# A change to a kernel

A Trainium2 kernel in raw Bass. Each change is traced through the code before it is run; then its result is given, and at the end why.

## The inputs

From the reference program:

~~~python
D_MODEL = 2048
BATCH = 1
SEQ = 512
DEPTH = 2
DEC_BATCH = 8
DEC_SEQ = 16
PAST_LEN = 128
CHUNK = 64
N_A_LAYERS = DEPTH // 2
N_B_LAYERS = DEPTH - N_A_LAYERS
MIX_WIDTH = (3 * D_MODEL) // 4
MEM_WIDTH = D_MODEL // 4
MEM_HEADS = 4
MEM_HEAD_DIM = MEM_WIDTH // MEM_HEADS
N_MEM = 256
SSM_GROUP = 16
SSM_GROUPS = MIX_WIDTH // SSM_GROUP
SSM_STATE = 64
SB_HEAD_DIM = 128
SB_HEADS = MIX_WIDTH // SB_HEAD_DIM
SB_BLOCK = 128
IN_WIDTH = 2 * MIX_WIDTH + 2 * MEM_WIDTH
OUT_WIDTH = MIX_WIDTH + MEM_WIDTH
EPS = 1e-6
DT_MIN = 1e-3
DT_MAX = 1e-1
kernel_name = 'yoco_s5_stickbreaking_stream_step'
~~~

The reference program's inputs, by name, type and shape:

~~~text
x_prompt: float32 [1, 512, 2048]
x_sample: float32 [8, 16, 2048]
cache_k: float32 [8, 128, 12, 128]
cache_v: float32 [8, 128, 12, 128]
cache_mem_k: float32 [2, 8, 256, 4, 128]
cache_mem_v: float32 [2, 8, 256, 4, 128]
state_ssm: float32 [1, 8, 96, 64, 2]
mem_prompt: float32 [1, 256, 2048]
w_in_a: float32 [1, 2048, 4096]
w_out_a: float32 [1, 2048, 2048]
g_pre_a: float32 [1, 2048]
g_post_a: float32 [1, 2048]
ssm_lam_re: float32 [1, 96, 64]
ssm_lam_im: float32 [1, 96, 64]
ssm_log_dt: float32 [1, 96]
ssm_b_re: float32 [1, 96, 64, 16]
ssm_b_im: float32 [1, 96, 64, 16]
ssm_c_re: float32 [1, 96, 16, 64]
ssm_c_im: float32 [1, 96, 16, 64]
ssm_d: float32 [1, 96, 16]
w_glu: float32 [1, 1536, 1536]
b_glu: float32 [1, 1536]
g_kv: float32 [2048]
w_kv: float32 [2048, 3072]
w_in_b: float32 [1, 2048, 4096]
w_out_b: float32 [1, 2048, 2048]
g_pre_b: float32 [1, 2048]
g_post_b: float32 [1, 2048]
w_mem_k: float32 [2, 2048, 512]
w_mem_v: float32 [2, 2048, 512]
~~~

## The kernel

This version passes the check below. Parts that the changes do not touch are left out, as marked.

~~~python
from contextlib import ExitStack
import math
import concourse.bass as bass
from concourse import mybir
F32 = mybir.dt.float32
F32R = mybir.dt.float32r
I32 = mybir.dt.int32
ALU = mybir.AluOpType
ACT = mybir.ActivationFunctionType
AX = mybir.AxisListType
ds = bass.ds
P = 128
D = 2048
KT = D // P
SEQ, NB, DSEQ = 512, 8, 16
NT = SEQ // P + 1
TOK = NT * P
HALF = TOK // 2
MIX, MEMW = 1536, 512
MIXB = MIX // P
NBLK = (2 * MIX + 2 * MEMW) // P
MH, NM = 4, 256
HEADS = MIX // P
EPS = 1e-6
SCALE = 1.0 / math.sqrt(P)
G, ST, GH = 96, 64, 16
PAIRS = G // 2
STEPS = 8
NC = TOK // STEPS
PC = SEQ // STEPS
JB = 8
# ... lines 32 to 40 stand in the diff
    def __call__(self, ins):
        ins.then_inc(self.sem, 1)
        self.n += 1
        return ins
    def count(self):
        return self.n if self.start is None else self.start[1] * self.start[2] + self.n
    def wait(self):
        self.eng.wait_ge(self.sem, self.count())
    def enter(self, i, per):
        self.start = (self.n, i, per)
    def leave(self, times):
        base, i, per = self.start
        assert self.n - base == per, (self.n - base, per)
        self.n = base + per * times
        self.start = None
def build(nc, io, out, scr):
    with ExitStack() as ctx:
        def sb(name, shape, dt=F32):
            return ctx.enter_context(nc.sbuf_tensor(name, shape, dt))
        def sem(name):
# ... lines 61 to 74 stand in the diff
            views = []
            for shape in shapes:
                n = int(math.prod(shape))
                v = FA[:, at:at + n]
                names = "abcde"[:len(shape)]
                if len(shape) > 1:
                    v = v.rearrange("p (" + " ".join(names) + ") -> p " + " ".join(names),
                                    **{names[k]: shape[k] for k in range(len(shape))})
                views.append(v)
                at += n
            assert at <= FN, at
            return views
        class Phase:
            def __init__(self, name, w, units, kts, cw, gcol, first):
                self.name, self.w, self.kts, self.cw, self.gcol, self.first = name, w, kts, cw, gcol, first
                self.upc = units
        phases = {}
        at = 0
        for name, w, kts, cw, gcol, chunks, upc in (
                ("mem", None, 2, RW, None, 4, 8),
                ("in_a", io["w_in_a"][0], 4, CW, 0, 16, 4),
                ("glu", io["w_glu"][0], 3, CW, None, 6, 4),
                ("out_a", io["w_out_a"][0], 2, RW, None, 4, 8),
                ("kv", io["w_kv"], 2, RW, 16, 6, 8),
                ("in_b", io["w_in_b"][0], 4, CW, 32, 16, 4),
                ("out_b", io["w_out_b"][0], 2, RW, None, 4, 8)):
            phases[name] = Phase(name, w, upc, kts, cw, gcol, at)
            phases[name].chunks = chunks
            at += chunks * upc
        UNITS = at
        TABLE = []
        for ph in phases.values():
# ... lines 107 to 146 stand in the diff
        def ahead(split, eng, ph, U, k):
            if isinstance(U, int):
                if U + LEAD < UNITS:
                    nph, nk = TABLE[U + LEAD]
                    split(eng, nph, U + LEAD, nk)
            else:
                split(eng, ph, U + LEAD, (k + LEAD) % ph.upc)
        def three(pe, acc, wh, wl, xh, xl, first, last):
            pe.matmul(acc, wh, xh, start=first, stop=False)
            pe.matmul(acc, wh, xl, start=False, stop=False)
            return pe.matmul(acc, wl, xh, start=False, stop=last)
        s_memset = sem("constants_set")
        s_vecd, s_vect, s_vec = sem("vector_rows_loaded"), sem("vector_rows_turned"), sem("vectors_ready")
        s_act, s_dve, s_pool = sem("scalar_steps"), sem("vector_steps"), sem("gpsimd_steps")
        s_rowd = [sem(f"row_loaded{k}") for k in range(4)]
        s_memd = sem("memory_rows_loaded")
        s_resd = [sem(f"residual_loaded{k}") for k in range(3)]
        s_row = sem("row_normalised")
        s_xt, s_xh, s_xl = sem("rows_turned"), sem("turned_high"), sem("turned_low")
        s_sq, s_rs = sem("squares_summed"), sem("rstd_ready")
        s_bank = {n: sem(f"bank_full_{n}") for n in phases}
        s_ev = {n: sem(f"bank_emptied_{n}") for n in phases}
        s_st = {n: [sem(f"stage_stored_{n}{k}") for k in range(2)] for n in ("mem", "in_a", "in_b")}
        s_par, s_parT, s_parE = sem("params_loaded"), sem("params_turned"), sem("params_copied")
        s_zero = sem("zeros_set")
        s_trig, s_sin, s_pw = sem("angles_ready"), sem("sines_ready"), sem("powers_ready")
        ROW, JUNK, ROW_ = place([(2, D), (D,), (2, D)])
        OUTROW, GB, JUNK2, ss4, RES_ = place([(NT, D), (D,), (RW,), (2, NT, 4), (D,)], at=2 * D)
        ROWS_IN = [ROW[:, 0], ROW[:, 1], ROW_[:, 0], ROW_[:, 1]]
        RES = [ROW[:, 0], ROW[:, 1], RES_]
        (U, CR, SR, CTH, W, FS, FO, KDS, BVT, TZ, HPZ, PW, PB, BR, BV, TMP, CP, BB, DT, KA, DTS) = place(
            [(2 * JB, NC), (2, P), (2 * P,), (384,), (2, JB, NC), (2, NB + 1, JB), (2 * P,), (JB, P), (2 * JB * P,),
             (2 * JB, P), (2, 2, JB, NC), (NPW, 2, PAIRS), (NPW, 2, JB), (2, JB, GH), (2, JB, STEPS, GH),
             (JB * (STEPS + 1) * GH,), (2, JB, STEPS + 1, GH), (2, JB, 2, GH), (G,), (6, 2, JB), (2 * JB,)])
        def x_rows(t):
            if t < NT - 1:
                return io["x_prompt"][0, P * t:P * t + P, :].rearrange("(c s) d -> s c d", s=STEPS)
            return io["x_sample"].rearrange("b (k s) d -> s (b k) d", s=STEPS)
        def x_rows_plain(t):
            if t < NT - 1:
                return io["x_prompt"][0, P * t:P * t + P, :]
            return io["x_sample"].rearrange("b i d -> (b i) d")
        VROW = JUNK[:, 0:P]
        PRM = TMP[:, 0:384].rearrange("p (a m) -> p a m", a=3)
        PRL, DRW, PRD = TMP[:, 384:386], TMP[:, 400:416], TMP[:, 512:640]
        CPF = CP.rearrange("p a b c d -> p (a b c d)")
        WV = BVT
        KST = BVT[:, :].rearrange("p (x j c) -> p x j c", x=4, j=JB)
        YS = W[:, :, :, :].rearrange("p r j c -> p (r j) c")
        def CPT(k, n=1):
            return CPF[:, PAIRS * k:PAIRS * (k + n)]
        s_u, s_crd, s_brd = sem("u_loaded"), sem("c_rows_loaded"), sem("b_loaded")
        s_cT, s_cTe = sem("c_turned"), sem("c_copied")
        s_bv, s_cp, s_bb = sem("bv_ready"), sem("cp_ready"), sem("b_blocks_ready")
        s_wvT, s_wve = sem("wv_turned"), sem("wv_copied")
        s_V, s_Ve = sem("v_products"), sem("v_copied")
        s_kd, s_kde, s_kst, s_tz = sem("lags_product"), sem("lags_copied"), sem("lags_stored"), sem("tz_loaded")
        s_hp, s_fs, s_fT, s_fTe, s_fst = sem("states_ready"), sem("finals_ready"), sem("finals_turned"), sem("finals_copied"), sem("finals_stored")
        s_y, s_ye, s_yst = sem("y_products"), sem("y_ready"), sem("y_stored")
        def prime_ssm(pool):
            for k, (s, n) in enumerate(((s_ye, 3), (s_y, 3), (s_wvT, 1), (s_kd, 1), (s_cp, 1), (s_hp, 1), (s_cT, 1),
                         (s_fT, 1), (s_fTe, 1), (s_yst, 128), (s_fst, 32), (s_kst, 16), (s_kde, 1), (s_bb, 1))):
                pool.memset(marks[0:1, k + 1:k + 2], 0.0).then_inc(s, n)
        def ssm_params(dve, mine):
            dve.wait_ge(s_par, 64)
            mine(dve.tensor_copy(PRM[0:48, 2, :].rearrange("j (q p) -> j q p", q=2),
                                 PRL[0:48, :].unsqueeze(2).broadcast_to([48, 2, ST])))
            dve.tensor_copy(PRD[0:G, :].rearrange("g (t h) -> g t h", h=GH),
                            DRW[0:G, :].unsqueeze(1).broadcast_to([G, STEPS, GH])).then_inc(s_parE, 1)
        def ssm_params2(dve, mine):
            def step(ins):
                mine(ins)
                mine.wait()
            ts, tt, stt = dve.tensor_scalar, dve.tensor_tensor, dve.scalar_tensor_tensor
            def nearest(o, x, factor):
                step(ts(o, x, factor, 12582912.0, ALU.mult, ALU.add))
                step(ts(o, o, -12582912.0, None, ALU.add))
            def exp(o, x, k, r):
                step(ts(x, x, -87.0, 88.0, ALU.max, ALU.min))
                nearest(k, x, 1.4426950408889634)
# ... lines 227 to 273 left out
        def complex_product(eng, mine, dst, a, b, t, ready=None):
            tt = eng.tensor_tensor
# ... lines 276 to 305 left out
        def ssm_pool(pool, mine, i):
            pool.wait_ge(s_cT, i + 1)
            pool.wait_ge(s_memset, 1)
            for q in range(2):
                for j, name in enumerate(("ssm_c_re", "ssm_c_im")):
                    src = io[name][0].rearrange("(x j q) h p -> x q j h p", q=2, j=JB)[ds(i, 1), q].rearrange("o j h p -> (o j) h p")
                    pool.dma_start(CR[:, j, q * ST:q * ST + ST], src).then_inc(s_crd, 16)
            src = io["state_ssm"][0].rearrange("b (x j q) p r -> x b j (q p r)", q=2, j=JB)[ds(i, 1)].rearrange("o b j f -> (o b) j f")
            pool.dma_start(SR[0:64, :], src).then_inc(s_crd, 16)
            for j, name in enumerate(("ssm_b_re", "ssm_b_im")):
                src = io[name][0].rearrange("(x j q) p h -> x (q p) j h", q=2, j=JB)[ds(i, 1)].rearrange("o m j h -> (o m) j h")
                pool.dma_start(BR[:, j, :, :], src).then_inc(s_brd, 16)
# ... lines 318 to 344 left out
        def ssm_pe(pe, ph, i):
# ... lines 346 to 363 left out
            def products_v(part):
# ... lines 365 to 369 left out
                for j in range(4):
                    jj = 4 * part + j
                    for r in range(2):
                        c = r * 2 * NC
                        ins = pe.matmul(PS[:, 4 + j, c:c + 2 * NC], WV[:, (r * JB + jj) * P:(r * JB + jj + 1) * P],
                                        U[:, 2 * jj:2 * jj + 2, :].rearrange("p q c -> p (q c)"), start=(r == 0), stop=True,
# ... lines 376 to 388 left out
            def products_y():
                pe.wait_ge(s_tz, i * 128 + 128)
                pe.wait_ge(s_kde, i + 2)
                for g in range(2 * JB):
                    o = PS[:, 4 + g // 6, (g % 6) * NC:(g % 6 + 1) * NC]
                    pe.matmul(o, TZ[:, g, :], U[:, g, :], start=(g % 6 == 0), stop=False, skip_group_check=True)
# ... lines 395 to 414 left out
        def ssm_act(act, mine, i):
            def early():
# ... lines 417 to 419 left out
                act.activation(CTH[:, 0:P], PS[:, 4, 0:P], ACT.Copy)
                act.activation(CTH[:, P:2 * P], PS[:, 4, P:2 * P], ACT.Copy, scale=-1.0)
                act.activation(CTH[:, 2 * P:384], PS[:, 4, 2 * P:384], ACT.Copy).then_inc(s_cTe, 1)
            def second():
# ... lines 424 to 426 left out
                for q in range(2):
                    r = slice(q * ST, q * ST + ST)
                    ins = act.activation(BB[r, :, :, q, :], BV[r, :, :, STEPS - 1, :], ACT.Copy)
# ... lines 430 to 433 left out
                src = scr["in_a"][ds(i * 2, 2)].rearrange("m (g h) (s c) -> s h (m g) c", h=GH, s=STEPS)
                for s in range(STEPS):
                    act.dma_start(U[s * GH:s * GH + GH, :, :], src[s]).then_inc(s_u, 16)
                act.wait_ge(s_wvT, i + 2)
                for x in range(4):
                    act.activation(WV[:, x * 512:(x + 1) * 512], PS[:, 4 + x, :], ACT.Copy).then_inc(s_wve, 1)
            def copy_v():
                for part in range(2):
# ... lines 442 to 444 left out
                    for j in range(4):
                        for q in range(2):
                            r = slice(q * ST, q * ST + ST)
                            ins = act.activation(W[r, :, 4 * part + j, :],
                                                 PS[r, 4 + j, 0:320].rearrange("p (r q c) -> p r q c", r=2, q=2)[:, :, q, :], ACT.Copy)
                    ins.then_inc(s_Ve, 1)
            def lags():
                act.wait_ge(s_kd, i + 2)
                act.wait_ge(s_kst, i * 16 + 16)
                for x in range(2):
                    ins = act.activation(KDS[0:32, 4 * x:4 * x + 4, :],
                                         PS[0:32, 4 + x, :].rearrange("p (j m) -> p j m", j=4), ACT.Copy)
# ... lines 457 to 460 left out
            def spread_lags():
# ... lines 462 to 464 left out
                src = scr["lags"].rearrange("(x g) h m -> x h g m", g=2 * JB)[ds(i, 1)].rearrange("o h g m -> (o h) g m")
                for s in range(STEPS):
                    act.dma_start(TZ[s * GH:s * GH + GH, :, s * GH:P], src[:, :, 0:P - s * GH]).then_inc(s_tz, 16)
            def late():
                act.wait_ge(s_fT, i + 2)
                act.wait_ge(s_fst, i * 32 + 32)
                act.activation(FO[0:72, :].rearrange("b (m r) -> b r m", r=2),
                               PS[0:72, 7, 0:2 * P].rearrange("b (r m) -> b r m", r=2), ACT.Copy).then_inc(s_fTe, 1)
# ... lines 473 to 482 left out
        def ssm_dve(dve, mine, i):
# ... lines 484 to 516 left out
            def fourth():
# ... lines 518 to 551 left out
                dve.tensor_tensor(YS, U[:], DTS[:].unsqueeze(2).broadcast_to([P, 2 * JB, NC]), ALU.mult).then_inc(s_fs, 1)
# ... lines 553 to 561 left out
        GTMP = [FA[:, FN - KT * TOK - TOK:FN - KT * TOK], MPT[:].rearrange("p t h m -> p (t h m)")[:, 0:TOK]]
        MQ, AM = place([(MH, TOK), (MIXB, TOK)], at=FN - KT * TOK)
# ... lines 564 to 576 left out
        SLOT = {(k, b): sl for k, b, sl in ROWS}
# ... lines 578 to 582 left out
        def layer_wait(eng, l, name, count):
            eng.wait_ge(mm[name], l * PER_LAYER[name] + count)
# ... lines 585 to 592 left out
        def mem_copied(eng, l, x):
            layer_wait(eng, l, "high_copied", TURN[x] + 1)
            layer_wait(eng, l, "low_copied", TURN[x] + 1)
        def mem_pe(pe, l, place_):
            for kind, t in [(k, t) for q, k, t in MEM_STEPS if q == place_]:
                if kind in "KP":
# ... lines 599 to 603 left out
                    if kind == "K":
                        layer_wait(pe, l, f"rows{SLOT['K', t]}", 16 * NTH["K", t])
                        src = MROWS[:, SLOT["K", t]]
                        tiles = [[src[:, mt, h * P:h * P + P] for h in range(MH)] for mt in range(2)]
# ... lines 608 to 677 left out
        def mem_act(act, l, unit):
# ... lines 679 to 688 left out
            for kind, t in [(k, t) for q, k, t in MEM_STEPS if q // 4 == unit]:
                if (kind, t) in TURN:
                    layer_wait(act, l, "turned", TURN[kind, t] + 1)
                if kind == "K":
                    if t == 0:
                        layer_wait(act, 0, "q_ordered", 1)
                    act.activation(KTM(t)[:, :, 0:P], tile_of_banks(6), ACT.Copy).then_inc(mm["high_copied"], 1)
                elif kind == "P":
# ... lines 697 to 700 left out
                    act.activation(MPT[:, 0, :, :], tile_of_banks(6), ACT.Copy).then_inc(mm["high_copied"], 1)
                    if t < NT - 2:
                        exps(t + 1)
                elif kind == "s" and t == NB - 1:
                    layer_wait(act, l, "values", NT - 1)
                    act.activation(MPT[:, 0, :, :], tile_of_banks(4), ACT.Copy).then_inc(mm["high_copied"], 1)
# ... lines 707 to 761 left out
        def mem_pool(pool, l, then):
            for n, (kind, b, slot) in enumerate(ROWS):
# ... lines 764 to 768 left out
                last = [y for y in ROWS[:n] if y[2] == slot][-1:]
                if slot >= 3:
# ... lines 771 to 778 left out
                if kind == "K":
                    src = out["mem_k_prompt"][l, 0] if b == 0 else io["cache_mem_k"][l, b - 1]
                else:
                    src = out["mem_v_prompt"][l, 0] if b < 0 else io["cache_mem_v"][l, b]
                pool.dma_start(MROWS[:, slot], src.rearrange("(t p) h d -> p t (h d)", p=P)).then_inc(mm[f"rows{slot}"], 16)
# ... lines 784 to 788 left out
        GB1, = place([(TOK,)], at=FN - KT * TOK - TOK)
# ... lines 790 to 800 left out
        def fill_high(act, first, k):
            xh, xl, e = fill_views(first, k)
            act.activation(xh, e, ACT.Copy).then_inc(s_fh, 1)
# ... lines 804 to 873 left out
        def sb_pool(pool, mine, i):
            for r in range(2):
# ... lines 876 to 887 left out
                for src, ready, done in ((SP_, s_sp, s_spm), (WT, s_w, s_wm)):
                    loop_wait(pool, ready, h * 3 + 3)
                    for x, c in DIAG + [NEW]:
                        v = src[:, x, c:c + P]
# ... lines 892 to 894 left out
                    v = src[:, NEW[0], NEW[1]:NEW[1] + P].rearrange("p (b i) -> p b i", b=NB)
                    pool.affine_select(out=v, in_=v, compare_op=ALU.is_ge, fill=0.0, base=0,
                                       pattern=[[-DSEQ, NB], [0, DSEQ]], channel_multiplier=1).then_inc(done, 1)
        def sb_act(act, i, r):
            h = i * 2 + r
            def turn():
# ... lines 901 to 905 left out
                for x in range(4):
                    n = min(4, 13 - 4 * x)
                    act.wait_ge(s_kt, h * 4 + 5 + x)
                    act.activation(KTB[:, 4 * x:4 * x + n, :], PS[:, 4 + x, 0:n * P].rearrange("p (j m) -> p j m", m=P), ACT.Copy).then_inc(s_kte, 1)
                act.wait_ge(s_q, h * 16 + 16)
                act.activation(QT[:], QR[:], ACT.Copy, scale=SCALE).then_inc(s_qt, 1)
# ... lines 912 to 923 left out
            def output():
                act.wait_ge(s_ost, h * 16 + 16)
                act.wait_ge(s_o, h * 2 + 3)
                act.activation(OS[:, 0:SEQ], PS[:, 7, :], ACT.Copy).then_inc(s_oe, 1)
                act.wait_ge(s_o, h * 2 + 4)
                act.activation(OS[:, SEQ:TOK], PS[:, 4, 0:P], ACT.Copy).then_inc(s_oe, 1)
# ... lines 930 to 950 left out
        def _(sp):
            def src_wide(w, k, kts, c0, cw):
                return w.rearrange("(k p) n -> p k n", p=P)[:, k * kts:(k + 1) * kts, c0:c0 + cw] if isinstance(c0, int) \
# ... lines 954 to 980 left out
        def unit_stationary(pe, ph, U, k, n, between=None):
            pe.wait_ge(s_wl, U + 1)
            pe.wait_ge(s_wh, U + 1)
            wh, wl = wview(WH, k % RING, ph), wview(WL, k % RING, ph)
            for q in range(4):
# ... lines 986 to 988 left out
                if k == 0 and not (isinstance(n, int) and n == 0):
                    pe.wait_ge(s_ev[ph.name], 4 * n - 3 + q)
                for kt in range(ph.kts):
                    last = k == ph.upc - 1 and kt == ph.kts - 1
                    x = (slice(None), k * ph.kts + kt, slice(h * HALF, h * HALF + HALF))
                    w = (slice(None), kt, slice(m * P, m * P + P))
                    ins = three(pe, PS[:, q, 0:HALF], wh[w], wl[w], XH[x], XL[x], k == 0 and kt == 0, last)
# ... lines 996 to 999 left out
        def unit_moving(pe, ph, U, k, n, tiles, fill=None):
            pe.wait_ge(s_wl, U + 1)
            pe.wait_ge(s_wh, U + 1)
            wh, wl = wview(WH, k % RING, ph), wview(WL, k % RING, ph)
            for t in range(tiles):
                if k == 0 and not (isinstance(n, int) and n == 0):
# ... lines 1006 to 1009 left out
                for kt in range(ph.kts):
                    xh, xl = XH[:, k * ph.kts + kt, P * t:P * t + P], XL[:, k * ph.kts + kt, P * t:P * t + P]
                    first, last = k == 0 and kt == 0, k == ph.upc - 1 and kt == ph.kts - 1
                    pe.matmul(PS[:, t, :], xh, wh[:, kt, :], start=first, stop=False)
                    pe.matmul(PS[:, t, :], xh, wl[:, kt, :], start=False, stop=False)
                    ins = pe.matmul(PS[:, t, :], xl, wh[:, kt, :], start=False, stop=last)
# ... lines 1016 to 1019 left out
        def bank_full(eng, ph, n, q, banks):
            if q == banks - 1:
                eng.wait_ge(s_wu, ph.upc * n + ph.first + ph.upc)
            else:
                eng.wait_ge(s_bank[ph.name], (banks - 1) * n + q + 1)
        def turn_bank(x):
            return 5 + x % 3
        def turn_rows(pe, r, row):
            for kg in range(4):
# ... lines 1029 to 1031 left out
                for j in range(4):
                    kt = 4 * kg + j
                    ins = pe.transpose(PS[:, turn_bank(x), j * P:(j + 1) * P], row[:, kt * P:(kt + 1) * P], ident[:])
# ... lines 1035 to 1045 left out
        def turned_high(act, r):
            for kg in range(4):
                x = 4 * r + kg
                act.wait_ge(s_xt, x + 1)
                act.activation(turned_view(XH, r, kg), bank_view(r, x), ACT.Copy).then_inc(s_xh, 1)
# ... lines 1051 to 1056 left out
        def stage_out(act, ph, n, q, banks, stage, width):
            bank_full(act, ph, n, q, banks)
            act.activation(stage, PS[:, q, 0:width], ACT.Copy).then_inc(s_ev[ph.name], 1)
        def rows_squared(act, src, col, done, junk):
            if done:
                act.wait_ge(s_sq, done)
            act.activation(junk, src, ACT.Square, accum_out=ss[:, col:col + 1]).then_inc(s_sq, 1)
# ... lines 1064 to 1071 left out
        def _(pe):
# ... lines 1073 to 1082 left out
            for j, (src, n) in enumerate(((PRM[0:48, 0, :], 48), (PRM[0:48, 1, :], 48), (PRM[0:48, 2, :], 48), (PRD[0:G, :], G))):
                ins = pe.transpose(PS[:, 7, 64 + 48 * j:64 + 48 * j + n], src, ident[0:n, 0:n])
# ... lines 1085 to 1148 left out
        def _(act):
# ... lines 1150 to 1152 left out
            for U in range(LEAD):
                split_high(act, phases["mem"], U, U)
            act.wait_ge(s_vect, 1)
            act.activation(vec[:, 0:60], PS[:, 7, 0:60], ACT.Copy).then_inc(s_vec, 1)
            act.wait_ge(s_vec, 1)
            ph = phases["mem"]
            for n in range(4):
                for k in range(ph.upc):
                    ahead(split_high, act, ph, ph.first + ph.upc * n + k, k)
# ... lines 1162 to 1182 left out
            def store_blocks(name, n, col, q):
                m, h = q // 2, q % 2
                ph = phases[name]
                if h == 0:
                    if not (isinstance(n, int) and n == 0):
                        act.wait_ge(s_st[name][m], n * 16)
                bank_full(act, ph, n, q, 4)
                act.activation(EST[:, m, h * HALF:h * HALF + HALF], PS[:, q, 0:HALF], ACT.Copy).then_inc(s_ev[name], 1)
                if h == 1:
                    act.wait_ge(s_ev[name], n * 4 + q + 1)
                    dst = scr[name][ds(col * 2 + m, 1)].rearrange("o p n -> (o p) n") if not isinstance(col, int) \
                        else scr[name][col * 2 + m]
                    act.dma_start(dst, EST[:, m, :]).then_inc(s_st[name][m], 16)
            def chunk(name, n, col, aux=()):
                ph = phases[name]
                for k in range(ph.upc):
                    ahead(split_high, act, ph, ph.upc * n + ph.first + k, k)
# ... lines 1200 to 1212 left out
            for n in range(13, 16):
                for k in range(ph.upc):
                    U = ph.upc * n + ph.first + k
                    ahead(split_high, act, ph, U, k)
# ... lines 1217 to 1224 left out
                    if n == 15 and k:
                        act.wait_ge(s_wu, U)
# ... lines 1227 to 1232 left out
            for n in range(ph.chunks):
                for k in range(ph.upc):
                    ahead(split_high, act, ph, ph.upc * n + ph.first + k, k)
# ... lines 1236 to 1261 left out
            def out_rows_squared(l):
                ph = phases[DST[l]]
                for n in range(ph.chunks):
                    for k in range(ph.upc):
                        ahead(split_high, act, ph, ph.upc * n + ph.first + k, k)
# ... lines 1267 to 1282 left out
            def kv_chunk(n, name, col):
                for k in range(ph.upc):
                    ahead(split_high, act, ph, ph.upc * n + ph.first + k, k)
                for t in range(NT):
                    if not (isinstance(n, int) and n == 0):
                        act.wait_ge(s_kvst[t], n * 16)
                    bank_full(act, ph, n, t, NT)
                    act.activation(KV_STAGE[:, t, :], PS[:, t, :], ACT.Copy).then_inc(s_ev["kv"], 1)
# ... lines 1291 to 1315 left out
            for n in range(13, 16):
                for k in range(ph.upc):
                    U = ph.upc * n + ph.first + k
                    ahead(split_high, act, ph, U, k)
# ... lines 1320 to 1332 left out
                    if n == 15 and k:
                        act.wait_ge(s_wu, U)
# ... lines 1335 to 1349 left out
        def _(dve):
# ... lines 1351 to 1353 left out
            for U in range(LEAD):
                split_low(dve, phases["mem"], U, U)
# ... lines 1356 to 1599 left out
def kernel(**inputs):
# ... lines 1601 to 1606 left out
    for name in inputs:
        a = _np.ascontiguousarray(inputs[name])
        arrays[f"in_{name}_dram"] = a
        io[name] = nc.dram_tensor(f"in_{name}_dram", a.shape, _mybir.dt.from_np(a.dtype), kind="ExternalInput").ap()
    out = {name: nc.dram_tensor(f"out_{name}", shape, F32, kind="ExternalOutput").ap() for name, shape in _OUTS}
    scr = {name: nc.dram_tensor(f"scratch_{name}", shape, F32, kind="Internal").ap() for name, shape in _SCRATCH}
# ... lines 1613 to 1615 left out
~~~

## The check

Each version is built for the chip and then run in the instruction-level simulator with its race detector on. The run must end, and the outputs must be finite and agree with the reference within bounds. A version can fail by a data race, a semaphore race, a deadlock, NaN or inf, wrong values, a read of memory that it has not written, or a refusal by the build. The simulator fills memory that was never written with NaN and refuses most reads of bytes that still belong to an earlier tile.

## Change 1, to the kernel above

~~~diff
--- before.py
+++ after.py
@@ -32,9 +32,10 @@
 BATCHES = PAIRS // JB
 CW = 256
 RW = 512
-LEAD = 3
+LEAD = 2
 RING = 4
 NPW = 23
+WL_AT = 208 * 1024 - 32
 class Order:
     def __init__(self, eng, sem):
         self.eng, self.sem, self.n, self.start = eng, sem, 0, None
@@ -61,14 +62,15 @@
             return ctx.enter_context(nc.semaphore(name))
         ctx.enter_context(nc.allow_non_contiguous_dma(reason="small tables and states"))
         XH, XL = sb("XH", [P, KT, TOK], F32R), sb("XL", [P, KT, TOK], F32R)
-        RAW = sb("RAW", [P, 2, 1024])
-        WH, WL = sb("WH", [P, RING, 1024], F32R), sb("WL", [P, RING, 1024], F32R)
+        WH = sb("WH", [P, RING, 1024], F32R)
+        WL = nc.alloc_sbuf_tensor_at("WL", [P, RING, 1024], F32R, offset=WL_AT)
+        RAW = nc.alloc_sbuf_tensor_at("RAW", [P, RING, 1024], F32, offset=WL_AT)
         EST = sb("EST", [P, 2, TOK])
         ident, tri, ones = sb("ident", [P, P]), sb("tri", [P, P]), sb("ones", [P, P])
         vec = sb("vec", [P, 64])
         ss, rstd, nhalf = sb("ss", [P, 32]), sb("rstd", [P, 32]), sb("nhalf", [P, NT])
         marks = sb("marks", [1, 40])
-        FN = 20640
+        FN = 22688
         FA = sb("FA", [P, FN])
         PS = ctx.enter_context(nc.psum_tensor("PS", [P, 8, 512], F32))
         def place(shapes, at=0):
@@ -107,40 +109,37 @@
             TABLE += [(ph, k) for c in range(ph.chunks) for k in range(ph.upc)]
         def wview(t, slot, ph):
             return t[:, slot, 0:ph.kts * ph.cw].rearrange("p (k c) -> p k c", k=ph.kts)
-        s_ld = [sem(f"weights_loaded{k}") for k in range(2)]
+        s_ld = [sem(f"weights_loaded{k}") for k in range(RING)]
         s_wh, s_wl, s_wu = sem("weights_high"), sem("weights_low"), sem("weights_used")
         def load_unit(eng, ph, U, k, src):
-            par = k % 2
-            if not (isinstance(U, int) and U < 2):
-                eng.wait_ge(s_wl, U - 1)
-                eng.wait_ge(s_wh, U - 1)
-            eng.dma_start(wview(RAW, par, ph), src).then_inc(s_ld[par], 16)
-        def split_high(eng, ph, U, k):
-            par, slot = k % 2, k % RING
-            eng.wait_ge(s_ld[par], (U - par) * 8 + 16)
+            slot = k % RING
             if not (isinstance(U, int) and U < RING):
                 eng.wait_ge(s_wu, U - RING + 1)
+            eng.dma_start(wview(RAW, slot, ph), src).then_inc(s_ld[slot], 16)
+        def split_high(eng, ph, U, k):
+            slot = k % RING
+            eng.wait_ge(s_ld[slot], (U - slot) * (16 // RING) + 16)
             if ph.gcol is None:
                 n = ph.kts * ph.cw
-                eng.activation(WH[:, slot, 0:n], RAW[:, par, 0:n], ACT.Copy).then_inc(s_wh, 1)
+                eng.activation(WH[:, slot, 0:n], RAW[:, slot, 0:n], ACT.Copy).then_inc(s_wh, 1)
             else:
                 for kt in range(ph.kts):
                     g = ph.gcol + (k % ph.upc) * ph.kts + kt
-                    ins = eng.activation(wview(WH, slot, ph)[:, kt, :], wview(RAW, par, ph)[:, kt, :], ACT.Copy,
+                    ins = eng.activation(wview(WH, slot, ph)[:, kt, :], wview(RAW, slot, ph)[:, kt, :], ACT.Copy,
                                          scale=vec[:, g:g + 1])
                 ins.then_inc(s_wh, 1)
         def split_low(eng, ph, U, k):
-            par, slot = k % 2, k % RING
+            slot = k % RING
             eng.wait_ge(s_wh, U + 1)
             n = ph.kts * ph.cw
             if ph.gcol is None:
-                eng.tensor_tensor(WL[:, slot, 0:n], RAW[:, par, 0:n], WH[:, slot, 0:n].bitcast(F32),
+                eng.tensor_tensor(WL[:, slot, 0:n], RAW[:, slot, 0:n], WH[:, slot, 0:n].bitcast(F32),
                                   ALU.subtract).then_inc(s_wl, 1)
             else:
                 for kt in range(ph.kts):
                     g = ph.gcol + (k % ph.upc) * ph.kts + kt
                     ins = eng.scalar_tensor_tensor(
-                        out=wview(WL, slot, ph)[:, kt, :], in0=wview(RAW, par, ph)[:, kt, :],
+                        out=wview(WL, slot, ph)[:, kt, :], in0=wview(RAW, slot, ph)[:, kt, :],
                         scalar=vec[:, g:g + 1], in1=wview(WH, slot, ph)[:, kt, :].bitcast(F32),
                         op0=ALU.mult, op1=ALU.subtract)
                 ins.then_inc(s_wl, 1)
~~~

### Trace

1. The diff, hunk by hunk.
 - Constants: `LEAD` goes from 3 to 2, and `WL_AT = 208 * 1024 - 32` is new.
 - Allocation: `WL` and `RAW` are both placed at `offset=WL_AT`. `RAW` grows from 2 to `RING` = 4 slots and is F32, while `WL` is F32R. `FN` goes from 20640 to 22688.
 - Semaphores: `s_ld` goes from 2 to 4 entries.
 - `load_unit`: the waits on `s_wl` and `s_wh` go, the wait on `s_wu` comes in, and the slot is `k % RING`.
 - `split_high`: it loses its own `s_wu` wait and waits on `s_ld[slot]` with a new formula.
 - `split_low`: it reads `RAW[:, slot]` and writes `WL[:, slot]`, which are the same bytes.

2. Space, in bytes per partition.
 - Before: XH and XL 81920, RAW 8192, WH and WL 32768, EST 5120, three squares 1536, vec 256, ss and rstd 256, nhalf 20, marks 160, FA 82560. The sum is 212788, under about 208 KiB.
 - After, ordinary allocations: 212788 - 8192 - 16384 + 8192 = 196404.
 - The placed pair covers 212960 to 212960 + 16384 = 229344, and 224 KiB is 229376. It ends 32 bytes inside the active partition.

3. Does the pair fall on the 16 KiB that the Trainium skill's SBUF size table reserves for DMA descriptors? That table gives the size, not the address.
 - If the reserve lies at the bottom, ordinary tensors run from 16384 to 16384 + 196404 = 212788. That is 172 bytes below `WL_AT`, with room for padding and small constants, and nothing overlaps.
 - If it lies at the top, the pair lies on it almost entirely, and gpsimd issues DMAs through software descriptors.
 - The allocation code is not printed. The numbers fit the bottom layout closely: FA grew by exactly the 8192 bytes that RAW gave up, and the gap is only 172 bytes. In the top layout over 16 KiB would stand empty. This remains an open risk but a small one.

4. `place` asserts `at <= FN`. The large SSM list sums to 20592 elements: 8976 through TZ, 2560 HPZ, 2208 PW, 368 PB, 256 BR, 2048 BV, 1152 TMP, 2304 CP, 512 BB, 208 for DT, KA and DTS. That is under 22688. The OUTROW list ends at 4096 + 10240 + 2048 + 512 + 40 + 2048 = 18984. Both fit.

5. The tail views move with FN. `MQ` starts at 12448 instead of 10400, `AM` at 15008 instead of 12960, and `GB1` and `GTMP[0]` at 11808 instead of 9760.
 - Could a moved view meet a head buffer that is still live? GB1 used to cover HPZ and now covers PW. AM used to cover PW to DTS and now covers BV to DTS. RES_ at 16936 to 18984 used to meet AM blocks 6 to 9 and now meets 3 to 6.
 - The tail only moves away from the low buffers U, W, TZ and OUTROW. The waits between SSM's last reads and the first AM writes are left out. No printed line orders one buffer of the SSM set but not the others, so no fault can be shown.

6. Load counts. `eng.wait_ge(s_ld[slot], (U - slot) * (16 // RING) + 16)`.
 - U=0: slot 0, target 16. U=3: slot 3, target 16. U=4: slot 0, 4*4+16 = 32, the second load of that slot. U=97: slot 1, 96*4+16 = 400 = 16*25, and units 1, 5, ..., 97 are 25 loads.
 - The slot comes from k, so every phase must start at a multiple of 4. Phase lengths are 32, 64, 24, 32, 48, 64 and 32, and every `upc` is 4 or 8, so U % 4 = k % 4. The last unit is 295: slot 3, 292*4+16 = 1184 = 16*74. The count is right.

7. Can two loads on one semaphore be in flight together, against the Trainium skill's DMA page, which asks for one semaphore per in-flight slot? Load U waits `s_wu >= U-3`, so units 0 to U-4 are used. PE uses unit U-4 only after `s_wh >= U-3`, and that split waited for load U-4's full count. The earlier DMA has therefore completed. Closed by `eng.wait_ge(s_wu, U - RING + 1)`.

8. Overwriting a slot. For U=4, the DMA writes RAW slot 0, which is also WL slot 0. The readers of those bytes were `split_high(0)`, `split_low(0)` and the matmuls with `wl`. `s_wu >= 1` comes after the matmuls, and PE had waited on both `s_wl` and `s_wh` before them. All three readers are ordered.

9. `split_high` no longer waits `s_wu` before writing WH slot 0 for U=4. The DMA was issued after the loading engine saw `s_wu >= 1`, and the Scalar engine waits for `s_ld[0] >= 32`, which needs that DMA. The order carries through the DMA.

10. In place: the Vector engine writes WL over RAW. Could ScalarE still be reading RAW? `eng.wait_ge(s_wh, U + 1)` precedes it, and in the gain branch the increment sits on the last of `kts` activations. Each subtraction reads and writes the same element at the same address. The two-port splitting hazard needs a single-source op in the Trainium skill's Vector page, and both ops here have two tensor inputs. Separate `kt` pieces cover disjoint columns. The gain branch's `scalar_tensor_tensor` reads exactly the piece it writes. The matmul then reads WL as F32R written by an op with an F32R output, after `s_wl >= U+1`.

11. Lead. The prologue splits units 0 and 1, and `ahead` at U splits U+2 with `(k + LEAD) % ph.upc`. At k=3 of a four-unit phase this gives 1, and U+2 is unit 1 of the next chunk. Integer U at phase ends goes through `TABLE[U + LEAD]`. Every unit is split once, in order.

12. Deadlock between splits and PE? Split U+2 needs load U+2, which needs `s_wu >= U-1`.
 - First trip: U=0 splits unit 2, with no wait. U=1 splits unit 3, with no wait. U=2 splits unit 4, needing `s_wu >= 1`, and unit 0 is already split.
 - Chunk boundary with next chunk at U0: before evacuating, ScalarE split U0+1, needing units through U0-3 used. PE blocks on `s_ev` only at U0. No circle.
 - Last chunks: `ahead` at U, then `wait_ge(s_wu, U)` needs unit U-1, which was split at U-3.
 - Last unit: U=293 splits 295, needing `s_wu >= 292`, met by units up to 291.

13. Other traffic on the loading engine. Earlier, load U needed split U-2, which itself needed `s_wu >= U-5`. Now it needs `s_wu >= U-3`, so the loader runs two units less far ahead. A circle would need a DMA placed after load U and required by PE for unit U-4 or U-5. The loader's program is left out. Nothing printed shows such a placement, so this stays a residual risk.

14. Could ScalarE wait, after `ahead` at U, on PE work placed beyond unit U+2? The memory steps use `q // 4 == unit` for ScalarE, while `mem_pe` goes by the place `q`, so both look tied to the same unit. `bank_full` at a chunk's end needs only units already split. The SSM positions are left out. Closed as far as printed.

15. Weighing. The slot protocol is consistent: `s_wu` frees both aliases, the load semaphore carries that order to WH, and `s_wh` guards the in-place subtraction. The riskiest new access is the DMA into RAW over WL, closed by `eng.wait_ge(s_wu, U - RING + 1)` in `load_unit`. The residual risks are the fixed address against the descriptor reserve and the unseen loader order. Neither is shown to fail, and the byte fit favours the address. The forecast is a pass.

Verdict before the run: it passes the check (chance of passing: 77 in 100).

### Result

The version passed the check. It also gave the right result on a Trainium2 chip.

## Why change 1 passed

A near version failed with a data race:

~~~text
RaceCondition: Single-core race (core 0)
WRITE(FA) without proper synchronization with prior op WRITE(RAW_50) that updates weights_loaded1 to 16, but this WRITE only waited on weights_loaded1 >= 0. The prior op is SDMA packets on HWDGE queue of SP (qSPDynamicHW) engines 0,1,2,3,4,5,6,7,8,9,10,11,12,13,14,15 (#3 on engine 0).
Prior Instruction I-57 :  SP DMACopy out=[dt.float32@RAW_50_set+1024:[[4096, 128], [512, 2], [1, 512]]] in=[dt.float32@in_w_mem_k_dram_set+131072:[[512, 128], [65536, 2], [1, 512]]] queue=qSPDynamicHW mode=Copy oob_is_err=True cce_op=AluOpType.bypass single_packet=False ant_dge_precooked=True  update:S[weights_loaded1]+=16
[cut]
~~~

From that version to this one:

~~~diff
--- before.py
+++ after.py
@@ -36,5 +36,5 @@
 RING = 4
 NPW = 23
-WL_AT = 192 * 1024
+WL_AT = 208 * 1024 - 32
 class Order:
     def __init__(self, eng, sem):
~~~

The easiest place to break was the fixed address. `WL` and `RAW` are placed with `alloc_sbuf_tensor_at`, so nothing printed keeps them clear of the ordinary tensors except `WL_AT = 208 * 1024 - 32`, which is 212960. The ordinary tensors sum to 196404 bytes. Placed above a 16 KiB reserve they end near 212788, 172 bytes below the pair before padding and small constants, and the pair ends at 229344 of 229376.

The near version differs only in `WL_AT = 192 * 1024`, or 196608. Its message names `WRITE(FA)` against the load into `RAW_50` at element 1024, slot 1, which starts at 200704. Ordinary tensors packed from 0 would end near 196404 and miss the pair, so the collision supports the start above the reserve. That base is inferred; the reserve's size comes from the Trainium skill's SBUF page and the overlap from the message.

Within the pair, `eng.wait_ge(s_wu, U - RING + 1)` holds each load until the slot's matmuls are done. `eng.wait_ge(s_wh, U + 1)` holds the in-place subtraction until ScalarE has read RAW. Removing either is not run.

The trace in hindsight. The forecast was right. Steps 2 and 3 decided it: the recount gives 196404, 212788, a gap of 172 bytes and an end at 229344, all as the trace has them. The near version's message settles step 3's doubt for the layout: FA reaches past 196608, which tensors packed from 0 would not. Step 3 had inferred this from the byte fit, since the allocator is not printed. Steps 5, 13 and 14 rested on left-out lines (the waits before the moved tail views, the loader's order, the SSM positions); the pass in the simulator settles them for its race detector and for deadlock, and the chip run gave the right result.

To carry over. When a change places a buffer at a fixed SBUF offset, add up the ordinary tensors in bytes from the base where they really start, reserve included, and check both ends of the placed range. When two buffers share its bytes, check that the load's wait covers the last reader of each.
